# Semaphore wait counts of the TensorE epilogue in the chunked RWKV-7 stage

A Trainium2 kernel in raw Bass, reviewed for correctness before it was run.

## The reference

~~~python
import numpy as np
import jax
import jax.numpy as jnp
from jax import lax
D_MODEL = 1024
BATCH = 1
SEQ = 2048
DEPTH = 1
GRID_W = 64
CTX_LEN = 256
RET_HEAD_DIM = 128
RET_WIDTH = D_MODEL // 2
RET_HEADS = RET_WIDTH // RET_HEAD_DIM
RET_CHUNK = 128
RET_EPS = 1e-5
ROPE_BASE = 10000.0
RWKV_HEAD_DIM = 64
RWKV_WIDTH = D_MODEL // 2
RWKV_HEADS = RWKV_WIDTH // RWKV_HEAD_DIM
DECAY_LORA = 64
ICLR_LORA = 64
GATE_LORA = 128
RWKV_EPS = 64e-5
N_EXPERTS = 16
EXPERT_FF = 1024
CAPACITY_FACTOR = 2
N_MOD = 6
NORM_EPS = 1e-6
STATE_SIZES = (RET_WIDTH, RET_WIDTH, RWKV_WIDTH, RWKV_WIDTH, DECAY_LORA, ICLR_LORA)
QUERY_SIZES = (RET_WIDTH, RET_WIDTH, RWKV_WIDTH, GATE_LORA, 2 * D_MODEL)
STATE_COLS = sum(STATE_SIZES)
IN_COLS = STATE_COLS + sum(QUERY_SIZES)
SHIFT_STATE_COLS = 2 * RWKV_WIDTH + DECAY_LORA + ICLR_LORA
SHIFT_QUERY_COLS = RWKV_WIDTH + GATE_LORA
SHIFT_COLS = SHIFT_STATE_COLS + SHIFT_QUERY_COLS
kernel_name = 'hybrid_retention_rwkv7_ecmoe_dit_layer'
def _split(z, sizes):
    offs = np.cumsum((0,) + tuple(sizes))
    return [z[..., int(offs[i]):int(offs[i + 1])] for i in range(len(sizes))]
def _ident(a):
    return a
def _flip(a):
    return a[:, ::-1]
def _heads(a, dim):
    return a.reshape(a.shape[:-1] + (a.shape[-1] // dim, dim))
def _rmsnorm(x, g):
    xf = x.astype(jnp.float32)
    y = xf * lax.rsqrt(jnp.mean(xf * xf, axis=-1, keepdims=True) + NORM_EPS)
    return (y * g.astype(jnp.float32)).astype(x.dtype)
def _head_norm(x, eps):
    xf = x.astype(jnp.float32)
    mu = jnp.mean(xf, axis=-1, keepdims=True)
    var = jnp.mean(jnp.square(xf - mu), axis=-1, keepdims=True)
    y = (xf - mu) * lax.rsqrt(var + eps)
    return y.reshape(y.shape[:-2] + (-1,))
def _rope_2d(x):
    n = x.shape[1]
    t = jnp.arange(n)
    half = x.shape[-1] // 2
    nfreq = half // 2
    inv = ROPE_BASE ** (-jnp.arange(nfreq, dtype=jnp.float32) / nfreq)
    ang = jnp.concatenate([(t // GRID_W).astype(jnp.float32)[:, None] * inv,
                           (t % GRID_W).astype(jnp.float32)[:, None] * inv], axis=-1)
    cos = jnp.cos(ang)[None, :, None, :].astype(x.dtype)
    sin = jnp.sin(ang)[None, :, None, :].astype(x.dtype)
    x1, x2 = x[..., :half], x[..., half:]
    return jnp.concatenate([x1 * cos - x2 * sin, x1 * sin + x2 * cos], axis=-1)
def _centred_shift(p, mu):
    prev = jnp.pad(p[:, :-1], ((0, 0), (1, 0), (0, 0)))
    nxt = jnp.pad(p[:, 1:], ((0, 0), (0, 1), (0, 0)))
    return p + mu[0] * (prev - p) + mu[1] * (nxt - p)
def _retention_chunkwise(q, k, v, log_gamma, r0):
    b, t, h, _ = q.shape
    dv = v.shape[-1]
    n_chunks = t // RET_CHUNK
    lg = log_gamma.astype(jnp.float32)
    pos = jnp.arange(RET_CHUNK, dtype=jnp.float32)
    diff = pos[:, None] - pos[None, :]
    intra = jnp.where(diff >= 0, jnp.exp(lg[:, None, None] * jnp.maximum(diff, 0.0)), 0.0)
    cross = jnp.exp(lg[None, :] * (pos[:, None] + 1.0))
    tail = jnp.exp(lg[None, :] * (RET_CHUNK - 1.0 - pos[:, None]))
    chunk_decay = jnp.exp(lg * RET_CHUNK)
    def to_chunks(a):
        a = a.astype(jnp.float32).reshape(b, n_chunks, RET_CHUNK, h, a.shape[-1])
        return jnp.moveaxis(a, 1, 0)
    def step(r, xs):
        qc, kc, vc = xs
        s = jnp.einsum('bihd,bjhd->bhij', qc, kc) * intra
        o = (jnp.einsum('bhij,bjhe->bihe', s, vc)
             + jnp.einsum('bihd,bhde->bihe', qc, r) * cross[None, :, :, None])
        r = r * chunk_decay[None, :, None, None] + jnp.einsum('bjhd,bjhe->bhde', kc * tail[None, :, :, None], vc)
        return r, o
    r_final, o = lax.scan(step, r0.astype(jnp.float32), (to_chunks(q), to_chunks(k), to_chunks(v)))
    o = jnp.moveaxis(o, 0, 1).reshape(b, t, h, dv)
    return o.astype(v.dtype), r_final
def _retention_final_state(k, v, log_gamma):
    t = k.shape[1]
    w = jnp.exp(log_gamma[None, :] * (t - 1.0 - jnp.arange(t, dtype=jnp.float32)[:, None]))
    return jnp.einsum('bjhd,bjhe->bhde', k.astype(jnp.float32) * w[None, :, :, None], v.astype(jnp.float32))
def _rwkv7_scan(s0, w, k, v, kk, a, r=None):
    seq = [w, k, v, kk, a] + ([] if r is None else [r])
    xs = tuple(jnp.moveaxis(t.astype(jnp.float32), 1, 0) for t in seq)
    def step(s, xt):
        wt, kt, vt, kkt, at = xt[:5]
        sa = jnp.einsum('bhvk,bhk->bhv', s, -kkt)
        s = (s * wt[:, :, None, :] + sa[..., None] * (kkt * at)[:, :, None, :]
             + vt[..., None] * kt[:, :, None, :])
        if r is None:
            return s, None
        return s, jnp.einsum('bhvk,bhk->bhv', s, xt[5])
    s, ys = lax.scan(step, s0, xs)
    if r is None:
        return s, None
    return s, jnp.moveaxis(ys, 0, 1).astype(v.dtype)
def _side_state(h, lp, latent):
    z = h @ lp['w_in'][:, :STATE_COLS]
    ret_k, ret_v = _split(z[..., :2 * RET_WIDTH], (RET_WIDTH, RET_WIDTH))
    zr = _centred_shift(z[..., 2 * RET_WIDTH:], lp['rwkv_mu'][:, :SHIFT_STATE_COLS])
    k, v, wd, ad = _split(zr, (RWKV_WIDTH, RWKV_WIDTH, DECAY_LORA, ICLR_LORA))
    ret_k = _heads(ret_k, RET_HEAD_DIM) * (RET_HEAD_DIM ** -0.5)
    if latent:
        ret_k = _rope_2d(ret_k)
    kk = _heads(k * lp['rwkv_k_k'], RWKV_HEAD_DIM).astype(jnp.float32)
    kk = kk * lax.rsqrt(jnp.sum(kk * kk, axis=-1, keepdims=True) + 1e-12)
    u = lp['rwkv_w0'][:, None, None, :] + jnp.einsum('btr,drc->dbtc', jnp.tanh(wd), lp['rwkv_w2'])
    w = jnp.exp(-jnp.exp(-jax.nn.softplus(-u.astype(jnp.float32)) - 0.5))
    a = jax.nn.sigmoid(lp['rwkv_a0'][:, None, None, :] + jnp.einsum('btr,drc->dbtc', ad, lp['rwkv_a2']))
    k_dir = k[None] * (1.0 + (a - 1.0) * lp['rwkv_k_a'])
    return {'ret_k': ret_k, 'ret_v': _heads(ret_v, RET_HEAD_DIM), 'kk': kk,
            'w': _heads(w, RWKV_HEAD_DIM), 'a': _heads(a, RWKV_HEAD_DIM),
            'k': _heads(k_dir, RWKV_HEAD_DIM), 'v': _heads(v, RWKV_HEAD_DIM)}
def _side_query(h, lp, latent):
    z = h @ lp['w_in'][:, STATE_COLS:]
    ret_q, ret_g = _split(z[..., :2 * RET_WIDTH], (RET_WIDTH, RET_WIDTH))
    zr = _centred_shift(z[..., 2 * RET_WIDTH:2 * RET_WIDTH + SHIFT_QUERY_COLS], lp['rwkv_mu'][:, SHIFT_STATE_COLS:])
    r, gd = _split(zr, (RWKV_WIDTH, GATE_LORA))
    merge = z[..., 2 * RET_WIDTH + SHIFT_QUERY_COLS:]
    ret_q = _heads(ret_q, RET_HEAD_DIM)
    if latent:
        ret_q = _rope_2d(ret_q)
    return {'ret_q': ret_q, 'ret_g': ret_g, 'r': _heads(r, RWKV_HEAD_DIM),
            'rwkv_g': jax.nn.sigmoid(gd) @ lp['rwkv_g2'], 'merge': jax.nn.sigmoid(merge)}
def _branch_merge(ret_o, rwkv_o, st, qu, lp):
    dt = qu['ret_g'].dtype
    y_ret = (jax.nn.silu(qu['ret_g']) * (_head_norm(ret_o, RET_EPS) * lp['ret_gn_g']).astype(dt)) @ lp['w_br_ret']
    r_k = lp['rwkv_r_k'].reshape(RWKV_HEADS, RWKV_HEAD_DIM)
    bonus = jnp.sum(qu['r'][None] * st['k'] * r_k, axis=-1, keepdims=True).sum(0) * st['v']
    y_rw = (_head_norm(rwkv_o, RWKV_EPS) * lp['rwkv_ln_g'] + lp['rwkv_ln_b']).astype(dt)
    y_rw = ((y_rw + bonus.reshape(bonus.shape[:-2] + (-1,))) * qu['rwkv_g']) @ lp['w_br_rwkv']
    g_ret, g_rw = jnp.split(qu['merge'], 2, axis=-1)
    return (g_ret * y_ret + g_rw * y_rw) @ lp['w_out']
def _token_mixer(h_lat, h_ctx, lp, ctx_out):
    st_l = _side_state(h_lat, lp, True)
    qu_l = _side_query(h_lat, lp, True)
    st_c = _side_state(h_ctx, lp, False)
    qu_c = _side_query(h_ctx, lp, False) if ctx_out else None
    log_gamma = -jnp.exp(lp['ret_log_decay'].astype(jnp.float32))
    b = h_lat.shape[0]
    zero_ret = jnp.zeros((b, RET_HEADS, RET_HEAD_DIM, RET_HEAD_DIM), jnp.float32)
    zero_rw = jnp.zeros((b, RWKV_HEADS, RWKV_HEAD_DIM, RWKV_HEAD_DIM), jnp.float32)
    ret_l, rw_l, ret_c, rw_c = [], [], [], []
    for d, f in enumerate((_ident, _flip)):
        if ctx_out:
            o, r_state = _retention_chunkwise(f(qu_c['ret_q']), f(st_c['ret_k']), f(st_c['ret_v']), log_gamma[d], zero_ret)
            ret_c.append(f(o))
        else:
            r_state = _retention_final_state(f(st_c['ret_k']), f(st_c['ret_v']), log_gamma[d])
        o, _ = _retention_chunkwise(f(qu_l['ret_q']), f(st_l['ret_k']), f(st_l['ret_v']), log_gamma[d], r_state)
        ret_l.append(f(o))
        s_state, o = _rwkv7_scan(zero_rw, f(st_c['w'][d]), f(st_c['k'][d]), f(st_c['v']), f(st_c['kk']),
                                 f(st_c['a'][d]), f(qu_c['r']) if ctx_out else None)
        if ctx_out:
            rw_c.append(f(o))
        _, o = _rwkv7_scan(s_state, f(st_l['w'][d]), f(st_l['k'][d]), f(st_l['v']), f(st_l['kk']),
                           f(st_l['a'][d]), f(qu_l['r']))
        rw_l.append(f(o))
    y_lat = _branch_merge(ret_l[0] + ret_l[1], rw_l[0] + rw_l[1], st_l, qu_l, lp)
    y_ctx = _branch_merge(ret_c[0] + ret_c[1], rw_c[0] + rw_c[1], st_c, qu_c, lp) if ctx_out else None
    return y_lat, y_ctx
def _expert_choice_ffn(h, w_router, w_gate, w_up, w_down):
    b, n, d = h.shape
    cap = CAPACITY_FACTOR * n // N_EXPERTS
    aff = jax.nn.softmax((h @ w_router).astype(jnp.float32), axis=-1)
    gate, idx = lax.top_k(jnp.swapaxes(aff, 1, 2), cap)
    xg = jax.vmap(lambda hb, ib: hb[ib])(h, idx)
    hid = jax.nn.silu(jnp.einsum('becd,edf->becf', xg, w_gate)) * jnp.einsum('becd,edf->becf', xg, w_up)
    out = jnp.einsum('becf,efd->becd', hid, w_down) * gate[..., None].astype(h.dtype)
    return jax.vmap(lambda ob, ib: jnp.zeros((n, d), ob.dtype).at[ib.reshape(-1)].add(ob.reshape(-1, d)))(out, idx)
def setup_inputs(seed: int = 0) -> dict:
    key = jax.random.key(seed)
    ks = iter(jax.random.split(key, 32))
    f32 = jnp.float32
    def nrm(shape, scale):
        return scale * jax.random.normal(next(ks), shape, f32)
    L, D = DEPTH, D_MODEL
    ret_init = jnp.log(-jnp.log1p(-(2.0 ** (-5.0 - jnp.arange(RET_HEADS, dtype=f32)))))
    return {
        'x': nrm((BATCH, SEQ, D), 1.0),
        'c': nrm((BATCH, D), 1.0),
        'ctx': nrm((BATCH, CTX_LEN, D), 1.0),
        'c_ctx': nrm((D,), 1.0),
        'w_mod': nrm((L, D, N_MOD * D), 0.5 * D ** -0.5),
        'b_mod': nrm((L, N_MOD * D), 0.02),
        'norm_g': 1.0 + nrm((L, 4, D), 0.05),
        'w_in': nrm((L, D, IN_COLS), D ** -0.5),
        'ret_log_decay': ret_init[None, None, :] + nrm((L, 2, RET_HEADS), 0.1),
        'ret_gn_g': 1.0 + nrm((L, RET_WIDTH), 0.05),
        'rwkv_mu': jax.random.uniform(next(ks), (L, 2, SHIFT_COLS), f32, 0.0, 0.5),
        'rwkv_k_k': 0.85 + nrm((L, RWKV_WIDTH), 0.05),
        'rwkv_k_a': 1.0 + nrm((L, RWKV_WIDTH), 0.05),
        'rwkv_r_k': nrm((L, RWKV_WIDTH), 0.1),
        'rwkv_w0': jax.random.uniform(next(ks), (L, 2, RWKV_WIDTH), f32, -6.0, 0.0),
        'rwkv_w2': nrm((L, 2, DECAY_LORA, RWKV_WIDTH), 0.5 * DECAY_LORA ** -0.5),
        'rwkv_a0': nrm((L, 2, RWKV_WIDTH), 0.1),
        'rwkv_a2': nrm((L, 2, ICLR_LORA, RWKV_WIDTH), ICLR_LORA ** -0.5),
        'rwkv_g2': nrm((L, GATE_LORA, RWKV_WIDTH), GATE_LORA ** -0.5),
        'rwkv_ln_g': 1.0 + nrm((L, RWKV_WIDTH), 0.05),
        'rwkv_ln_b': nrm((L, RWKV_WIDTH), 0.02),
        'w_br_ret': nrm((L, RET_WIDTH, D), RET_WIDTH ** -0.5),
        'w_br_rwkv': nrm((L, RWKV_WIDTH, D), RWKV_WIDTH ** -0.5),
        'w_out': nrm((L, D, D), D ** -0.5),
        'w_router': nrm((L, D, N_EXPERTS), D ** -0.5),
        'w_gate': nrm((L, N_EXPERTS, D, EXPERT_FF), D ** -0.5),
        'w_up': nrm((L, N_EXPERTS, D, EXPERT_FF), D ** -0.5),
        'w_down': nrm((L, N_EXPERTS, EXPERT_FF, D), EXPERT_FF ** -0.5),
    }
def reference(x, c, ctx, c_ctx, w_mod, b_mod, norm_g, w_in, ret_log_decay, ret_gn_g, rwkv_mu,
              rwkv_k_k, rwkv_k_a, rwkv_r_k, rwkv_w0, rwkv_w2, rwkv_a0, rwkv_a2, rwkv_g2,
              rwkv_ln_g, rwkv_ln_b, w_br_ret, w_br_rwkv, w_out, w_router, w_gate, w_up, w_down):
    for l in range(DEPTH):
        last = l == DEPTH - 1
        lp = {'w_in': w_in[l], 'ret_log_decay': ret_log_decay[l], 'ret_gn_g': ret_gn_g[l],
              'rwkv_mu': rwkv_mu[l], 'rwkv_k_k': rwkv_k_k[l], 'rwkv_k_a': rwkv_k_a[l], 'rwkv_r_k': rwkv_r_k[l],
              'rwkv_w0': rwkv_w0[l], 'rwkv_w2': rwkv_w2[l], 'rwkv_a0': rwkv_a0[l], 'rwkv_a2': rwkv_a2[l],
              'rwkv_g2': rwkv_g2[l], 'rwkv_ln_g': rwkv_ln_g[l], 'rwkv_ln_b': rwkv_ln_b[l],
              'w_br_ret': w_br_ret[l], 'w_br_rwkv': w_br_rwkv[l], 'w_out': w_out[l]}
        ng = norm_g[l]
        sh1, sc1, g1, sh2, sc2, g2 = jnp.split((jax.nn.silu(c) @ w_mod[l] + b_mod[l])[:, None, :], N_MOD, axis=-1)
        csh1, csc1, cg1, csh2, csc2, cg2 = jnp.split(jax.nn.silu(c_ctx) @ w_mod[l] + b_mod[l], N_MOD, axis=-1)
        h_lat = _rmsnorm(x, ng[0]) * (1.0 + sc1) + sh1
        h_ctx = _rmsnorm(ctx, ng[0]) * (1.0 + csc1) + csh1
        y_lat, y_ctx = _token_mixer(h_lat, h_ctx, lp, not last)
        x = x + g1 * _rmsnorm(y_lat, ng[1])
        h2 = _rmsnorm(x, ng[2]) * (1.0 + sc2) + sh2
        x = x + g2 * _rmsnorm(_expert_choice_ffn(h2, w_router[l], w_gate[l], w_up[l], w_down[l]), ng[3])
        if not last:
            ctx = ctx + cg1 * _rmsnorm(y_ctx, ng[1])
            hc2 = _rmsnorm(ctx, ng[2]) * (1.0 + csc2) + csh2
            ctx = ctx + cg2 * _rmsnorm(_expert_choice_ffn(hc2, w_router[l], w_gate[l], w_up[l], w_down[l]), ng[3])
    return x
_drawn_inputs = setup_inputs
def setup_inputs(seed=0):
    import zlib
    import numpy as np
    out = dict(_drawn_inputs(seed))
    spreads = {}
    factors = {'rwkv_ln_b': 7.867, 'rwkv_a0': 3.592, 'rwkv_w2': 2.667}
    for name, (base, spread) in spreads.items():
        noise = np.random.default_rng([zlib.crc32(name.encode()), seed]).standard_normal(out[name].shape)
        drawn = base * np.exp(spread * noise) if base else spread * noise
        out[name] = jnp.asarray(drawn.astype(out[name].dtype))
    for name, factor in factors.items():
        out[name] = (out[name] * factor).astype(out[name].dtype)
    return out
~~~

## The kernel before

This version deadlocked:

~~~text
DeadlockException: Deadlock detected!
simulate(): machine quiescent with 5 timeline(s) still parked — deadlock:
  core 0 I-3899: parked on SemWait { wait: SyncWait { sync_type: semaphore, id: 154, ant_name: Some("rwc__yc"), wait_mode: sem_ge_imm, wait_value: Some(38), wait_reg: None }, receive_overhead_ns: 0 }
  core 0 I-4341: parked on SemWait { wait: SyncWait { sync_type: semaphore, id: 116, ant_name: Some("rwc__rhm"), wait_mode: sem_ge_imm, wait_value: Some(38), wait_reg: None }, receive_overhead_ns: 4 }
  core 0 I-4723: parked on SemWait { wait: SyncWait { sync_type: semaphore, id: 114, ant_name: Some("rwc__em"), wait_mode: sem_ge_imm, wait_value: Some(74), wait_reg: None }, receive_overhead_ns: 11 }
  core 0 I-5737: parked on SemWait { wait: SyncWait { sync_type: semaphore, id: 144, ant_name: Some("rwc__sgu"), wait_mode: sem_ge_imm, wait_value: Some(39), wait_reg: None }, receive_overhead_ns: 12 }
  core 0 I-5837: parked on SemWait { wait: SyncWait { sync_type: semaphore, id: 96, ant_name: Some("barrier_Pool_Activation_PE_DVE_SP_gather"), wait_mode: sem_ge_imm, wait_value: Some(4), wait_reg: None }, receive_overhead_ns: 8 }
  The program has branches, so an instruction said to be still to come may never run.
  Core 0: PE is stuck at I-5737 (EventSemaphore, just before kernel.py:810): rwc__sgu (Sem144) is 38 and must be >= 39. Everything found on this core that adds to it has run; ACT I-4211 (Activation, kernel.py:506) is the last in program order.
[cut]
~~~

Parts that the change does not touch are left out, as marked.

~~~python
from contextlib import ExitStack
import numpy as np
import concourse.bass as bass
from concourse import mybir
F32 = mybir.dt.float32
F32R = mybir.dt.float32r
BF16 = mybir.dt.bfloat16
I32 = mybir.dt.int32
U32 = mybir.dt.uint32
ALU = mybir.AluOpType
ACT = mybir.ActivationFunctionType
AX = mybir.AxisListType
P = 128
D = 1024
KT = D // P
CTX, LAT = 256, 2048
TOK = CTX + LAT
NT = TOK // P
CT = CTX // P
RH, RD = 4, 128
WH, WD = 8, 64
HALF = 512
NE, CAP, FF = 16, 256, 1024
MOD = 6 * D
EPS = 1e-6
RET_EPS, RWKV_EPS = 1e-5, 64e-5
DEC = float(np.exp(-0.5))
ds = bass.ds
Z_RK, Z_RV, Z_K, Z_V, Z_WA, Z_GD, Z_RQ, Z_R, Z_RG, Z_MG = 0, 4, 8, 12, 16, 17, 18, 22, 26, 30
NZ = 46
START = 1
class Room:
# ... lines 33 to 43 left out
    def sb(self, name, shape, dt=F32):
        return self.stack.enter_context(self.nc.sbuf_tensor(f"{self.tag}__{name}", list(shape), dt))
    def ps(self, name, shape, dt=F32):
        return self.stack.enter_context(self.nc.psum_tensor(f"{self.tag}__{name}", list(shape), dt))
    def sem(self, name, start=None):
        self.sems.append((self.nc.alloc_semaphore(f"{self.tag}__{name}"), self.start if start is None else start))
# ... lines 50 to 70 left out
def projection(nc, T):
    EARLY = 2 * D // 256
    LATE = 4 * D // 256
# ... lines 74 to 153 left out
def rwkv_channels(nc, T):
    W = TOK + 1
    SEGS = [(0, CTX, 0), (CTX + 1, W, CTX)]
    with Room(nc, "rch", start=0) as room:
# ... lines 158 to 164 left out
        X = [sb(f"X{u}", [P, W + 2]) for u in range(3)]
        Y = [sb(f"Y{u}", [P, W]) for u in range(2)]
# ... lines 167 to 182 left out
        BL = [(512 * b, min(512, W - 512 * b)) for b in range(5)]
        zT = T["zT"].rearrange("(n p) t -> n p t", p=P)
        tiled = {n: T[n].rearrange("(n p) t -> n p t", p=P) for n in ("kS", "kkn", "kka", "vS", "rS", "rrk", "gT")}
        JOBS = [("wa", 0, Z_WA, 8), ("gd", 0, Z_GD, 13)]
# ... lines 187 to 340 left out
def rwkv_chunks(nc, T):
    C = P
    NG, GH = 2, 4
    LEV = 6
    with Room(nc, "rwc") as room:
# ... lines 346 to 362 left out
        AR = [sb(f"AR{d}", [P, 4, 2, C]) for d in range(2)]
        beta, kappa = [sb(n, [P, 4, C]) for n in ("beta", "kappa")]
        BK = [sb(f"BK{d}", [P, WH, 4, C]) for d in range(2)]
# ... lines 366 to 368 left out
        R, U = sb("R", [P, HALF]), sb("U", [P, HALF])
        H = [sb(f"H{d}", [P, 4, WD]) for d in range(2)]
# ... lines 371 to 375 left out
        XB, TP, TTP = [[room.ps(f"{n}{g}", [P, 512]) for g in range(NG)] for n in ("XB", "TP", "TTP")]
        PB = [room.ps(f"PB{u}", [P, 512]) for u in range(2)]
        MB = (XB, PB, XB, TTP)
# ... lines 379 to 381 left out
        N = dict(um=1, am=1, m1=4, trm=3, bonm=1, t0m=2, xm=12, tm=12, ttm=12, em=2, gm=6, rhm=1, y1m=1, uum=1, ym=1, sm=1,
                 m1d=8, xb0=2, tt0=2, xd=12, ed=2, gd=6, hadd=1, hup=2,
                 scan=1, kd1=1, dd=1, kd2=1, dd2=1, bd=1, fld=1, dld=1, betad=1, kappad=1,
                 atb=2, tbc=12, ttc=10, t32=2, tt32=2, sgu=1, asg=1, eal=1, erho=1, ebk=1, fex=1, trc=3, bonc=1,
                 rhc=1, uc=1, yc=1, al=1, rho=1, bonp=1, imt=2)
        S = {n: sem(n) for n in N}
        y_out, b_out = sem("y_out"), sem("b_out")
        block = room.block()
        NLD = 8
# ... lines 391 to 397 left out
        def _(sp):
# ... lines 399 to 414 left out
            READERS = (("am", 1), ("kd1", 1), ("kd2", 1), ("bd", 1), ("al", 1), ("rho", 1), ("bonp", 1), ("trm", 3))
# ... lines 416 to 496 left out
        def _(act):
# ... lines 498 to 502 left out
            def rates(d, at, ahead):
                act.wait_ge(S["um"], at("um", 1, ahead) + START)
                act.wait_ge(S["dd2"], at("dd2", 0, ahead) + START)
                act.activation(sg[:, :, :], f4(PB[0]), ACT.Sigmoid).then_inc(S["sgu"], 1)
                act.wait_ge(S["am"], at("am", 1, ahead) + START)
                act.wait_ge(S["bd"], at("bd", 0, ahead) + START)
                act.activation(av[:, :, :], f4(PB[1]), ACT.Sigmoid).then_inc(S["asg"], 1)
            def scales(d):
                return (D, DEC, D2, -DEC) if d == 0 else (D2, -DEC, D, DEC)
# ... lines 512 to 550 left out
            def copies(l, at):
# ... lines 552 to 557 left out
                if l:
                    for g in range(NG):
                        act.wait_ge(S["ttm"], at("ttm", 2 * (l - 1) + g + 1) + START)
                        cp(TTb[:, g, :, :], f4(TTP[g]), "ttc")
            def right_side(at):
                act.wait_ge(S["rhm"], at("rhm", 1) + START)
                act.wait_ge(S["uum"], at("uum") + START)
# ... lines 565 to 573 left out
            def body(i, d, at):
# ... lines 575 to 577 left out
                copies(1, at)
                right_side(at)
                copies(2, at)
                copies(3, at)
# ... lines 582 to 599 left out
            def epilogue(at):
                right_side(at)
                solved(at)
                outputs(at)
            halves(act, prologue, body, epilogue)
        @block.vector
        def _(ve):
            tt = ve.tensor_tensor
            ve.wait_ge(const_ok, 4 + START)
            def running(d, at, ahead):
                ve.wait_ge(S["sgu"], at("sgu", 1, ahead) + START)
                ve.wait_ge(S["dld"], at("dld", 0, ahead) + START)
                ve.wait_ge(S["fld"], at("fld", 0, ahead) + START)
                ve.tensor_tensor_scan(L[:, :, :].rearrange("p q t -> p (q t)"), scanm[:, :, :].rearrange("p q t -> p (q t)"),
                                      sg[:, :, :].rearrange("p q t -> p (q t)"), 0.0, ALU.mult, ALU.add).then_inc(S["scan"], 1)
            def key1(d, at, ahead):
                ve.wait_ge(S["asg"], at("asg", 1, ahead) + START)
                ve.wait_ge(S["bonp"], at("bonp", 0, ahead) + START)
                ve.scalar_tensor_tensor(kd[:, :, :], av[:, :, :], -1.0, ld[d]["kka"][:, :, :], ALU.add, ALU.mult).then_inc(S["kd1"], 1)
# ... lines 619 to 629 left out
            def removal(d, at, ahead):
                ve.scalar_tensor_tensor(bb[:, :, :], av[:, :, :], -1.0, ld[d]["kkn"][:, :, :], ALU.mult, ALU.mult).then_inc(S["bd"], 1)
            def carried(d, at, ahead):
                enter, leave = (L[:, :, 63], D[:, :, C - 1]) if d == 0 else (D[:, :, C - 1], L[:, :, 63])
                ve.wait_ge(S["dld"], at("dld", 0, ahead) + START)
                ve.wait_ge(S["fex"], at("fex", 0, ahead) + START)
                tt(fl[:, :], enter, dl[d][:, :], ALU.add).then_inc(S["fld"], 1)
                ve.wait_ge(S["fld"], at("fld", 1, ahead) + START)
                ve.tensor_copy(dl[d][:, :], leave).then_inc(S["dld"], 1)
            def scaled(d, at, ahead):
                ve.wait_ge(S["ebk"], at("ebk", 1, ahead) + START)
                ve.wait_ge(S["bd"], at("bd", 1, ahead) + START)
                ve.wait_ge(S["trm"], at("trm", 0, ahead) + START)
                tt(beta[:, :, :], bb[:, :, :], e_bk[:, :, :], ALU.mult).then_inc(S["betad"], 1)
                tt(kappa[:, :, :], kd[:, :, :], e_bk[:, :, :], ALU.mult).then_inc(S["kappad"], 1)
            def masked(q, d, at, ahead):
                ve.wait_ge(S["m1"], at("m1", q + 1, ahead) + START)
                for o in range(2):
                    tt(BK[d][:, 2 * q + o, :, :], f4(MB[q][o]), quad[:, d, :, :], ALU.mult).then_inc(S["m1d"], 1)
            def seeds(g, d, at, ahead):
                ve.wait_ge(S["atb"], at("atb", g + 1, ahead) + START)
                tt(Xb[:, g, :, :], ATb[:, g, :, :], firstb[:, d, None, :].to_broadcast([P, GH, C]), ALU.mult).then_inc(S["xb0"], 1)
                ve.wait_ge(S["xb0"], at("xb0", g + 1, ahead) + START)
                tt(TTb[:, g, :, :], Xb[:, g, :, :], identb[:, None, :].to_broadcast([P, GH, C]), ALU.add).then_inc(S["tt0"], 1)
            def starts(d, at, ahead, state=None):
                masked(0, d, at, ahead)
                masked(1, d, at, ahead)
                if state:
                    state()
                masked(2, d, at, ahead)
                seeds(0, d, at, ahead)
                masked(3, d, at, ahead)
                seeds(1, d, at, ahead)
            def levels(l, d, at):
                for g in range(NG):
                    ve.wait_ge(S["xm"], at("xm", 2 * l + g + 1) + START)
                    tt(Xb[:, g, :, :], f4(XB[g]), level[:, d, l, None, :].to_broadcast([P, GH, C]), ALU.mult).then_inc(S["xd"], 1)
            def errors(g, at):
                ve.wait_ge(S["em"], at("em", g + 1) + START)
                ve.wait_ge(S["imt"], at("imt") + START)
                tt(Er[:, g, :, :], f4(PB[1]), ImT[:, g, :, :], ALU.add).then_inc(S["ed"], 1)
            def refine(r, g, at):
                ve.wait_ge(S["gm"], at("gm", 2 * r + g + 1) + START)
                tt(Gr[:, g, :, :], f4(PB[1]), TT32[:, g, :, :], ALU.add).then_inc(S["gd"], 1)
            def prologue(at):
                for part in (running, key1, centred, key2, exclusive, removal, carried, scaled):
                    part(0, at, 0)
                starts(0, at, 0)
            def body(i, d, at):
                e = 1 - d
                def state():
                    ve.wait_ge(S["sm"], at("sm", 1) + START)
                    ve.wait_ge(S["fex"], at("fex", 1, 1) + START)
                    hb = Hb[e][:, :, :, :]
                    for o in range(2):
                        r = slice(64 * o, 64 * o + 64)
                        ins = tt(H[e][r, :, :], TP[0][r, 0:256].rearrange("p (q c) -> p q c", q=4), hb[r, :, o, :], ALU.add)
                    ins.then_inc(S["hadd"], 1)
                levels(0, d, at)
                running(e, at, 1)
                key1(e, at, 1)
                levels(1, d, at)
                errors(0, at)
                errors(1, at)
                centred(e, at, 1)
                key2(e, at, 1)
                levels(2, d, at)
                refine(0, 0, at)
                exclusive(e, at, 1)
                removal(e, at, 1)
                refine(0, 1, at)
                levels(3, d, at)
                refine(1, 0, at)
                carried(e, at, 1)
                refine(1, 1, at)
                levels(4, d, at)
                refine(2, 0, at)
                refine(2, 1, at)
                scaled(e, at, 1)
                levels(5, d, at)
                starts(e, at, 1, state)
                ve.wait_ge(S["hadd"], at("hadd", 1) + START)
                for o in range(2):
                    r = slice(64 * o, 64 * o + 64)
                    tt(Hb[e][r, :, o, :], H[e][r, :, :], F[r, :, None].to_broadcast([64, 4, WD]), ALU.mult).then_inc(S["hup"], 1)
            def epilogue(at):
                for g in range(NG):
                    errors(g, at)
                for r in range(3):
                    for g in range(NG):
                        refine(r, g, at)
            halves(ve, prologue, body, epilogue)
        @block.tensor
        def _(pe):
            mm = pe.matmul
            pe.wait_ge(const_in, 16 * 14 + START)
            pe.wait_ge(const_ok, 4 + START)
            def low_rank(d, at, ahead, i):
                pe.wait_ge(lds[d], i * (16 * NLD) + 16 * NLD + START)
                if ahead:
                    pe.wait_ge(S["trc"], at("trc", 0, ahead) + START)
                for q in range(4):
                    m = mm(f4(PB[0])[:, q, :], w2[:, d, q * P:q * P + P], wS[d][:, :], start=True, stop=True)
                m.then_inc(S["um"], 1)
                if ahead:
                    pe.wait_ge(S["bonc"], at("bonc", 0, ahead) + START)
                for q in range(4):
                    m = mm(f4(PB[1])[:, q, :], a2[:, d, q * P:q * P + P], aS[d][:, :], start=True, stop=True)
                m.then_inc(S["am"], 1)
            def pairs(q, d, at, ahead):
                for n in ("betad", "kappad", "al", "rho"):
                    pe.wait_ge(S[n], at(n, 1, ahead) + START)
                if q == 0 and ahead:
                    pe.wait_ge(S["xd"], at("xd", 0, ahead) + START)
                if q == 1 and ahead:
                    pe.wait_ge(S["yc"], at("yc", 0, ahead) + START)
                    pe.wait_ge(S["uc"], at("uc", 0, ahead) + START)
                if q == 1 and not ahead:
                    pe.wait_ge(S["asg"], at("asg", 1) + START)
                if q == 2:
                    pe.wait_ge(S["m1d"], at("m1d", 2, ahead) + START)
                if q == 3 and ahead:
                    pe.wait_ge(S["tt32"], at("tt32", 0, ahead) + START)
                for j, src in enumerate((beta, kappa)):
                    for o in range(2):
                        r = slice(64 * o, 64 * o + 64)
                        m = mm(MB[q][o][:, 256 * j:256 * j + 256], src[r, q, :], AR[d][r, q, :, :].rearrange("p a c -> p (a c)"),
                               start=True, stop=True)
                m.then_inc(S["m1"], 1)
            def turn(d, at, ahead):
                for j, src in enumerate((beta, kappa, ld[d]["vS"])):
                    if j < 2:
                        pe.wait_ge(S["m1d"], at("m1d", 3 + j, ahead) + START)
                    else:
                        pe.wait_ge(S["trc"], at("trc", 1, ahead) + START)
                    for q in range(4):
                        m = pe.transpose(f4(PB[j % 2])[:, q, :], src[:, q, :], ident[:, :])
                    m.then_inc(S["trm"], 1)
                pe.wait_ge(S["trc"], at("trc", 2, ahead) + START)
                pe.wait_ge(S["bonp"], at("bonp", 1, ahead) + START)
                for q in range(4):
                    m = mm(PB[1][:, 2 * q:2 * q + 2], bon[:, q, :], ones2[:, :], start=True, stop=True)
                m.then_inc(S["bonm"], 1)
            def prologue(at):
                low_rank(0, at, 0, 0)
                for q in range(4):
                    pairs(q, 0, at, 0)
                turn(0, at, 0)
            def inverse_seed(at):
                pe.wait_ge(S["hadd"], at("hadd") + START)
                pe.wait_ge(S["t32"], at("t32") + START)
                for g in range(NG):
                    pe.wait_ge(S["tt0"], at("tt0", g + 1) + START)
                    for h in range(GH):
                        mm(f4(TP[g])[:, h, :], TTb[:, g, h, :], identb[:, :], start=(h == 0), stop=False, skip_group_check=True)
                    pe.wait_ge(S["m1d"], at("m1d", 8) + START)
                    mm(TTP[g][:, :], identb[:, :], TTb[:, g, :, :].rearrange("p h c -> p (h c)"), start=True, stop=False,
                       skip_group_check=True).then_inc(S["t0m"], 1)
            def couple(l, at):
                for g in range(NG):
                    pe.wait_ge(S["tbc"], at("tbc", 2 * l + g + 1) + START)
                    for h in range(GH):
                        m = mm(f4(XB[g])[:, h, :], ATb[:, g, h, :], Tb[:, g, h, :], start=True, stop=True)
                    m.then_inc(S["xm"], 1)
            def double(l, at):
                for g in range(NG):
                    pe.wait_ge(S["xd"], at("xd", 2 * l + g + 1) + START)
                    if l:
                        pe.wait_ge(S["ttc"], at("ttc", 2 * (l - 1) + g + 1) + START)
                    for h in range(GH):
                        m = mm(f4(TP[g])[:, h, :], TTb[:, g, h, :], Xb[:, g, h, :], start=False, stop=l == LEV - 1, skip_group_check=True)
                    m.then_inc(S["tm"], 1)
                    for h in range(GH):
                        m = mm(f4(TTP[g])[:, h, :], Xb[:, g, h, :], TTb[:, g, h, :], start=False, stop=l == LEV - 1, skip_group_check=True)
                    m.then_inc(S["ttm"], 1)
            def right_side(e, at):
                pe.wait_ge(S["sgu"], at("sgu", 1, 1) + START)
                pe.wait_ge(S["hup"], at("hup") + START)
                pe.wait_ge(S["trc"], at("trc") + START)
                for q in range(4):
                    mm(f4(PB[0])[:, q, :], AR[e][:, q, 0, :], Hb[e][:, q, :, :].rearrange("p o c -> p (o c)"), start=(q == 0), stop=False,
                       skip_group_check=True)
                for n in range(WH):
                    m = mm(PB[0][:, WD * n:WD * n + WD], BK[e][:, n, 2, :], v_t[e][:, WD * n:WD * n + WD], start=False, stop=True,
                           skip_group_check=True)
                m.then_inc(S["rhm"], 1)
            def errors(g, e, at):
                if g == 0:
                    pe.wait_ge(S["asg"], at("asg", 1, 1) + START)
                    pe.wait_ge(S["t32"], at("t32") + START)
                else:
                    pe.wait_ge(S["ed"], at("ed", 1) + START)
                for h in range(GH):
                    m = mm(f4(PB[1])[:, h, :], BK[e][:, GH * g + h, 0, :], T32[:, g, h, :], start=True, stop=True)
                m.then_inc(S["em"], 1)
            def refine(r, g, at):
                if r == 0 and g == 0:
                    pe.wait_ge(S["ed"], at("ed", 2) + START)
                    pe.wait_ge(S["tt32"], at("tt32") + START)
                else:
                    pe.wait_ge(S["gd"], at("gd", 2 * r + g) + START)
                for h in range(GH):
                    m = mm(f4(PB[1])[:, h, :], Er[:, g, h, :], (Gr if r else TT32)[:, g, h, :], start=True, stop=True)
                m.then_inc(S["gm"], 1)
            def outputs1(e, at):
                pe.wait_ge(S["rhc"], at("rhc", 1) + START)
                for q in range(4):
                    mm(f4(PB[0])[:, q, :], Hb[e][:, q, :, :].rearrange("p o c -> p (o c)"), AR[e][:, q, 1, :], start=(q == 0), stop=False,
                       skip_group_check=True)
                for n in range(WH):
                    r = slice(64 * (n % 2), 64 * (n % 2) + 64)
                    m = mm(f4(PB[0])[r, n // 2, :], v_t[e][:, WD * n:WD * n + WD], BK[e][:, n, 3, :], start=False, stop=False,
                           skip_group_check=True)
                m.then_inc(S["y1m"], 1)
            def solve(at):
                pe.wait_ge(S["gd"], at("gd", 6) + START)
                for n in range(WH):
                    m = mm(PB[1][:, WD * n:WD * n + WD], Gr[:, n // GH, n % GH, :], R[:, WD * n:WD * n + WD], start=True, stop=True)
                m.then_inc(S["uum"], 1)
            def outputs2(e, at):
                pe.wait_ge(S["uc"], at("uc", 1) + START)
                for n in range(WH):
                    r = slice(64 * (n % 2), 64 * (n % 2) + 64)
                    m = mm(f4(PB[0])[r, n // 2, :], U[:, WD * n:WD * n + WD], BK[e][:, n, 1, :], start=False, stop=True,
                           skip_group_check=True)
                m.then_inc(S["ym"], 1)
            def state(e, at):
                pe.wait_ge(S["t32"], at("t32", 1) + START)
                for key, val in ((kappa_t, v_t[e]), (beta_t, U)):
                    for n in range(WH):
                        r, c = slice(64 * (n % 2), 64 * (n % 2) + 64), slice(WD * (n // 2), WD * (n // 2) + WD)
                        at_n = slice(WD * n, WD * n + WD)
                        m = mm(TP[0][r, c], key[e][:, at_n], val[:, at_n], start=(key is kappa_t and n < 2), stop=key is beta_t,
                               skip_group_check=True)
                m.then_inc(S["sm"], 1)
            def body(i, d, at):
                e = 1 - d
                inverse_seed(at)
                low_rank(e, at, 1, i + d)
                couple(0, at)
                double(0, at)
                couple(1, at)
                right_side(e, at)
                errors(0, e, at)
                double(1, at)
                errors(1, e, at)
                outputs1(e, at)
                for l in (2, 3, 4):
                    couple(l, at)
                    refine(l - 2, 0, at)
                    double(l, at)
                    refine(l - 2, 1, at)
                couple(5, at)
                solve(at)
                double(5, at)
                outputs2(e, at)
                pairs(0, e, at, 1)
                state(e, at)
                for q in range(1, 4):
                    pairs(q, e, at, 1)
                turn(e, at, 1)
            def epilogue(at):
                right_side(1, at)
                errors(0, 1, at)
                errors(1, 1, at)
                outputs1(1, at)
                for r in range(3):
                    for g in range(NG):
                        refine(r, g, at)
                solve(at)
                outputs2(1, at)
            halves(pe, prologue, body, epilogue)
def rwkv_output(nc, T):
    NL, B = LAT // P, 4
    with Room(nc, "rwo") as room:
        sb, sem = room.sb, room.sem
        ident, ln, eps = sb("ident", [P, P]), sb("ln", [P, 2, 4]), sb("eps", [P, 1])
        spread = sb("spread", [2 * WH, 4, P])
        y, v, g, w = [[sb(f"{n}{u}", s) for u in range(B)] for n, s in (
            ("y", [P, 2, 4, P]), ("v", [P, 4, P]), ("g", [P, 4, P]), ("w", [P, 4, P]))]
        b = [sb(f"b{u}", [P, 2, WH]) for u in range(B)]
        ys, yn, wn, wb, wg = [[sb(f"{n}{u}", [P, 4, P]) for u in range(2)] for n in ("ys", "yn", "wn", "wb", "wg")]
        bT = [sb(f"bT{u}", [2 * WH, P]) for u in range(2)]
        st6, mv, sd, rs, nm = [[sb(f"{n}{u}", s) for u in range(2)] for n, s in (
            ("st6", [P, WH, 6]), ("mv", [P, WH, 2]), ("sd", [P, WH]), ("rs", [P, WH]), ("nm", [P, WH]))]
        sp_, yp, bp = [[room.ps(f"{n}{u}", [P, 4, P]) for u in range(2)] for n in ("ysp", "yp", "bp")]
        bt = room.ps("bt", [P, 512])
        y_in, rows_in, w_out = [[sem(f"{n}{u}") for u in range(B)] for n in ("y_in", "rows_in", "w_out")]
        (const_in, eps_ok, ys_ok, s_turned, bn, aggr, rooted, rec, nm_ok, yn_ok, y_turned, bt_turned, bt_ok, b_spread, wn_ok, wb_ok, wg_ok, w_ok) = [
            sem(n) for n in ("const_in", "eps_ok", "ys_ok", "s_turned", "bn", "aggr", "rooted", "rec", "nm_ok", "yn_ok", "y_turned", "bt_turned",
                             "bt_ok", "b_spread", "wn_ok", "wb_ok", "wg_ok", "w_ok")]
        block = room.block()
        row = lambda t, n, lo=0: t[:, lo + n * P:lo + (n + 1) * P].rearrange("(q p) t -> p q t", p=P)
        @block.sync
        def _(sp):
            def load_y(n):
                for d in range(2):
                    sp.dma_start(y[n % B][:, d, :, :], row(T["y"][d], n, CTX)).then_inc(y_in[n % B], 16)
            def load(n):
                for d in range(2):
                    sp.dma_start(b[n % B][:, d, :], T["bonus"][d, CTX + n * P:CTX + (n + 1) * P, :]).then_inc(rows_in[n % B], 16)
                sp.dma_start(v[n % B][:, :, :], row(T["vS"], n, CTX)).then_inc(rows_in[n % B], 16)
                sp.dma_start(g[n % B][:, :, :], row(T["gT"], n)).then_inc(rows_in[n % B], 16)
            load_y(0)
            sp.dma_start(ident[:, :], T["ident"]).then_inc(const_in, 16)
            sp.dma_start(spread[:, :, :], T["spread"]).then_inc(const_in, 16)
            with nc.allow_non_contiguous_dma("channel parameters over partitions"):
                for j, n in enumerate(("rwkv_ln_g", "rwkv_ln_b")):
                    sp.dma_start(ln[:, j, :], T[n].rearrange("a (t p) -> p (a t)", p=P)).then_inc(const_in, 16)
            load(0)
            for n in range(1, B):
                load_y(n)
                load(n)
            for n in range(NL + 1):
                if n + B < NL:
                    sp.wait_ge(ys_ok, n + 1 + START)
                    load_y(n + B)
                if n:
                    sp.wait_ge(w_ok, n + START)
                    sp.dma_start(row(T["ywT"], n - 1), w[(n - 1) % B][:, :, :]).then_inc(w_out[(n - 1) % B], 16)
                    if n - 1 + B < NL:
                        load(n - 1 + B)
            for u in range(B):
                sp.wait_ge(w_out[u], 16 * (NL // B) + START)
        @block.gpsimd
        def _(gp):
            for n in range(NL):
                u = n % 2
                gp.wait_ge(wn_ok, n + 1 + START)
                gp.wait_ge(wb_ok, n + 1 + START)
                if n >= 2:
                    gp.wait_ge(w_ok, n - 1 + START)
                gp.tensor_tensor(wg[u][:, :, :], wn[u][:, :, :], wb[u][:, :, :], ALU.add).then_inc(wg_ok, 1)
                gp.wait_ge(wg_ok, n + 1 + START)
                if n >= B:
                    gp.wait_ge(w_out[n % B], 16 * (n // B) + START)
                gp.tensor_tensor(w[n % B][:, :, :], wg[u][:, :, :], g[n % B][:, :, :], ALU.mult).then_inc(w_ok, 1)
        @block.vector
        def _(ve):
            ve.memset(eps[:, :], RWKV_EPS).then_inc(eps_ok, 1)
            def both(n):
                ve.wait_ge(y_in[n % B], 32 * (n // B + 1) + START)
                if n >= 2:
                    ve.wait_ge(s_turned, n - 1 + START)
                ve.tensor_tensor(ys[n % 2][:, :, :], y[n % B][:, 0, :, :], y[n % B][:, 1, :, :], ALU.add).then_inc(ys_ok, 1)
            def bonus(n):
                u = n % 2
                ve.wait_ge(b_spread, n + 1 + START)
                if n >= 2:
                    ve.wait_ge(wg_ok, n - 1 + START)
                ve.tensor_tensor(wb[u][:, :, :], bp[u][:, :, :], v[n % B][:, :, :], ALU.mult).then_inc(wb_ok, 1)
            both(0)
            for n in range(NL):
                u = n % 2
                if n + 1 < NL:
                    both(n + 1)
                ve.wait_ge(s_turned, n + 1 + START)
                if n >= 2:
                    ve.wait_ge(aggr, n - 1 + START)
                yt = sp_[u][:, :, :].rearrange("p q (o c) -> p (q o) c", o=2)
                for h in range(WH):
                    ins = ve.bn_stats(st6[u][:, h, :], yt[:, h, :])
                ins.then_inc(bn, 1)
                ve.wait_ge(bn, n + 1 + START)
                if n >= 2:
                    ve.wait_ge(rooted, n - 1 + START)
                    ve.wait_ge(nm_ok, n - 1 + START)
                for h in range(WH):
                    ins = ve.bn_aggr(mv[u][:, h, :], st6[u][:, h, :])
                ins.then_inc(aggr, 1)
                if n:
                    bonus(n - 1)
                ve.wait_ge(rooted, n + 1 + START)
                if n >= 2:
                    ve.wait_ge(yn_ok, n - 1 + START)
                ve.reciprocal(rs[u][:, :], sd[u][:, :]).then_inc(rec, 1)
                ve.wait_ge(rec, n + 1 + START)
                ve.scalar_tensor_tensor(nm[u][:, :], mv[u][:, :, 0], -1.0, rs[u][:, :], ALU.mult, ALU.mult).then_inc(nm_ok, 1)
            bonus(NL - 1)
        @block.scalar
        def _(act):
            act.wait_ge(const_in, 64 + START)
            act.wait_ge(eps_ok, 1 + START)
            def bonus_rows(n):
                act.wait_ge(bt_turned, n + 1 + START)
                if n >= 2:
                    act.wait_ge(b_spread, n - 1 + START)
                act.activation(bT[n % 2][:, :], bt[0:2 * WH, 0:P], ACT.Copy).then_inc(bt_ok, 1)
            def weighted(n):
                u = n % 2
                act.wait_ge(y_turned, n + 1 + START)
                if n >= 2:
                    act.wait_ge(wg_ok, n - 1 + START)
                for q in range(4):
                    ins = act.activation(wn[u][:, q, :], yp[u][:, q, :], ACT.Identity, scale=ln[:, 0, q:q + 1], bias=ln[:, 1, q:q + 1])
                ins.then_inc(wn_ok, 1)
            for n in range(NL):
                u = n % 2
                act.wait_ge(aggr, n + 1 + START)
                if n >= 2:
                    act.wait_ge(rec, n - 1 + START)
                act.activation(sd[u][:, :], mv[u][:, :, 1], ACT.Sqrt, bias=eps[:, :]).then_inc(rooted, 1)
                bonus_rows(n)
                act.wait_ge(nm_ok, n + 1 + START)
                if n >= 2:
                    act.wait_ge(y_turned, n - 1 + START)
                yt = sp_[u][:, :, :].rearrange("p q (o c) -> p (q o) c", o=2)
                yo = yn[u][:, :, :].rearrange("p q (o c) -> p (q o) c", o=2)
                for h in range(WH):
                    ins = act.activation(yo[:, h, :], yt[:, h, :], ACT.Identity, scale=rs[u][:, h:h + 1], bias=nm[u][:, h:h + 1])
                ins.then_inc(yn_ok, 1)
                if n:
                    weighted(n - 1)
            weighted(NL - 1)
        @block.tensor
        def _(pe):
            pe.wait_ge(const_in, 64 + START)
            def turn_sum(n):
                pe.wait_ge(ys_ok, n + 1 + START)
                if n >= 2:
                    pe.wait_ge(yn_ok, n - 1 + START)
                for q in range(4):
                    t = pe.transpose(sp_[n % 2][:, q, :], ys[n % 2][:, q, :], ident[:, :])
                t.then_inc(s_turned, 1)
            def turn_bonus(n):
                pe.wait_ge(rows_in[n % B], 64 * (n // B + 1) + START)
                if n:
                    pe.wait_ge(bt_ok, n + START)
                pe.transpose(bt[0:2 * WH, 0:P], b[n % B][:, :, :].rearrange("p d h -> p (d h)"), ident[:, :]).then_inc(bt_turned, 1)
            turn_sum(0)
            turn_bonus(0)
            for n in range(NL):
                u = n % 2
                if n + 1 < NL:
                    turn_sum(n + 1)
                pe.wait_ge(bt_ok, n + 1 + START)
                if n >= 2:
                    pe.wait_ge(wb_ok, n - 1 + START)
                for q in range(4):
                    t = pe.matmul(bp[u][:, q, :], spread[:, q, :], bT[u][:, :], start=True, stop=True)
# ... lines 1070 to 1078 left out
def branch_products(nc, T):
    W, NB, NM, NS, NG = 512, LAT // 512, KT, 4, 4
# ... lines 1081 to 1200 left out
def mixer_output(nc, T):
    NL, NW = LAT // P, 6
# ... lines 1203 to 1444 left out
def choose(nc, T):
    SEG = LAT // 8
    ROUNDS = 15
    HI, LO, NF = 32, 8, 5
    MAGIC = 1.5 * 2.0 ** 23
    with Room(nc, "cho") as room:
        sb, sem = room.sb, room.sem
        A = sb("A", [P, SEG])
# ... lines 1453 to 1620 left out
def experts(nc, T):
    NC, W = 6, 512
    ALL = NE * NC
    ZEROED = 8 * (LAT // P)
# ... lines 1625 to 1835 left out
def output(nc, T):
    NL, B, W = LAT // (2 * P), 4, 2
# ... lines 1838 to 1906 left out
def norm_rows(nc, T, ident, pick, rowmod, scale, biasT, cond, hT):
    NX, KA = 3, 6
    EARLY, LATE = 2 * D // 256, 4 * D // 256
# ... lines 1910 to 2039 left out
def project(nc, T, hT):
    with Room(nc, "zp") as r2:
# ... lines 2042 to 2049 left out
        BLOCKS = [(0, CTX)] + [(CTX + 512 * b, 512) for b in range(4)]
        RUNS = [(0, 18, 0, ACT.Copy), (18, 8, 1, ACT.Copy), (26, 4, 1, ACT.Silu), (30, 16, 1, ACT.Sigmoid)]
# ... lines 2052 to 2118 left out
def retention(nc, T):
    C, NB = P, 8
    KS = RD ** -0.5
    LAST = NT - 1
# ... lines 2123 to 2557 left out
def shape_constants():
# ... lines 2559 to 2563 left out
    out["cosT"] = np.tile(np.cos(ang).T, (2, 1)).astype(f)
    out["sinT"] = np.tile(np.sin(ang).T, (2, 1)).astype(f)
# ... lines 2566 to 2579 left out
    out["pick2"] = np.tile(np.eye(32, 2, dtype=f), (4, 1))
    out["pick16"] = np.tile(np.eye(32, NE, dtype=f), (4, 1))
# ... lines 2582 to 2587 left out
    out["ident2"] = np.tile(np.eye(64, dtype=f), (2, 1))
# ... lines 2589 to 2599 left out
    out["iota"] = np.tile(np.arange(CAP, dtype=f), (P, 1))
    out["bits"] = np.tile(np.arange(1, 4, dtype=np.int32)[None, :] << np.arange(28, -1, -2, dtype=np.int32)[:, None], (P, 1, 1))
# ... lines 2602 to 2606 left out
INPUTS = ("c", "c_ctx", "b_mod", "norm_g", "ret_log_decay", "ret_gn_g", "rwkv_mu", "rwkv_k_k", "rwkv_k_a", "rwkv_r_k", "rwkv_w0",
          "rwkv_w2", "rwkv_a0", "rwkv_a2", "rwkv_g2", "rwkv_ln_g", "rwkv_ln_b", "w_br_ret", "w_br_rwkv", "w_out", "w_router")
SCRATCH = {"mod_rows": [2, MOD], "zT": [NZ * P, TOK], "kS": [HALF, TOK], "kkn": [HALF, TOK], "kka": [HALF, TOK], "vS": [HALF, TOK],
# ... lines 2610 to 2627 left out
STAGES = (projection, rwkv_channels, rwkv_chunks, retention, rwkv_output,
          branch_products, mixer_output, choose, experts, output)
def build(nc, arrays):
    T = {n: nc.dram_tensor(f"in_{n}", list(v.shape), I32 if v.dtype == np.int32 else F32, kind="ExternalInput").ap()
         for n, v in arrays.items()}
    for n, shape in SCRATCH.items():
        T[n] = nc.dram_tensor(f"s_{n}", shape, F32).ap()
    T["slots"] = nc.dram_tensor("s_slots", [NE, CAP], I32).ap()
    T["out"] = nc.dram_tensor("out", [LAT, D], F32, kind="ExternalOutput").ap()
# ... lines 2637 to 2648 left out
~~~

## The change

The chunk pipeline prepares the next step, inverts the current one and finishes the previous one in each body. After the last body an epilogue finishes the last step. `right_side` and `errors` now take an `ahead` argument, so a body still waits for the sigmoid copies of its own `low_rank` products. The epilogue, which issues no `low_rank`, waits only for the copies that already exist, so the pipeline can drain and the stage can end.

~~~diff
--- before.py
+++ after.py
@@ -801,10 +801,10 @@
                     m.then_inc(S["tm"], 1)
                     for h in range(GH):
                         m = mm(f4(TTP[g])[:, h, :], Xb[:, g, h, :], TTb[:, g, h, :], start=False, stop=l == LEV - 1, skip_group_check=True)
                     m.then_inc(S["ttm"], 1)
-            def right_side(e, at):
-                pe.wait_ge(S["sgu"], at("sgu", 1, 1) + START)
+            def right_side(e, at, ahead=1):
+                pe.wait_ge(S["sgu"], at("sgu", 1, ahead) + START)
                 pe.wait_ge(S["hup"], at("hup") + START)
                 pe.wait_ge(S["trc"], at("trc") + START)
                 for q in range(4):
                     mm(f4(PB[0])[:, q, :], AR[e][:, q, 0, :], Hb[e][:, q, :, :].rearrange("p o c -> p (o c)"), start=(q == 0), stop=False,
@@ -812,11 +812,11 @@
                 for n in range(WH):
                     m = mm(PB[0][:, WD * n:WD * n + WD], BK[e][:, n, 2, :], v_t[e][:, WD * n:WD * n + WD], start=False, stop=True,
                            skip_group_check=True)
                 m.then_inc(S["rhm"], 1)
-            def errors(g, e, at):
+            def errors(g, e, at, ahead=1):
                 if g == 0:
-                    pe.wait_ge(S["asg"], at("asg", 1, 1) + START)
+                    pe.wait_ge(S["asg"], at("asg", 1, ahead) + START)
                     pe.wait_ge(S["t32"], at("t32") + START)
                 else:
                     pe.wait_ge(S["ed"], at("ed", 1) + START)
                 for h in range(GH):
@@ -888,11 +888,11 @@
                 for q in range(1, 4):
                     pairs(q, e, at, 1)
                 turn(e, at, 1)
             def epilogue(at):
-                right_side(1, at)
-                errors(0, 1, at)
-                errors(1, 1, at)
+                right_side(1, at, 0)
+                errors(0, 1, at, 0)
+                errors(1, 1, at, 0)
                 outputs1(1, at)
                 for r in range(3):
                     for g in range(NG):
                         refine(r, g, at)
~~~

## The check

The check is the build for the chip, then a run in the instruction-level simulator with its race detector on. The run must end, and the outputs must be finite and agree with the reference within bounds. The ways it can end:

A. it passes
B. a data race: two accesses to the same memory (SBUF, PSUM or DRAM) that nothing orders, a PSUM bank conflict among them
C. a semaphore race: a wait that different increments can meet, or an increment or clear that is not ordered with a wait and can change what the wait sees
D. deadlock or hang: instructions wait on each other for ever, whether the build finds the cycle, the simulator stops, or the run times out
E. NaN or inf turns up in an output or on the way
F. wrong values: finite, but they differ from the reference by more than the check allows
G. a read of memory that was never written or still holds another tile's data, or an access out of bounds
H. the build refuses the kernel: no space, an operand or instruction that the hardware rules do not allow, or a check of the builder such as low-precision accumulation
I. the chip stops the program with an error

## The review, before the run

**Index in the epilogue.** The old hang needed `sgu` >= 39, which is index 36 + ahead 1 + 1 + START. It stood at 38, so there were 37 increments: the prologue plus 36 bodies. With `ahead=0` the waits on `sgu` and `asg` become 38, and body 35 has already met both. The other parked waits fit one epilogue: `rhm` 38, `em` 74, `yc` 38.

**Remaining epilogue counts.**
- `hup` needs 73 and gets 72 + 1.
- `t32` needs 73 and gets 72 + 1. `tt32` is the same.
- `em`/`ed`, `gm`/`gd`, `rhc`, `uum` and `uc` alternate between PE and its consumers as they do in a body.

No second deadlock shows.

**Operands.** The epilogue reads `AR[1]`, `BK[1]`, `v_t[1]` and `Hb[1]` for step 35. Body 35 prepares direction 0, so these buffers are not being rewritten. `T32` and `TT32` are complete under their waits.

**PSUM banks inside a body.** These orders close:
- `low_rank` waits `trc` at 3(s+1) before it writes PB[0], and `bonc` at s+1 before it writes PB[1].
- `right_side` then waits `sgu`, and `errors(0)` waits `asg`, before each reuses its bank.
- `pairs(1)` waits `yc` and `uc`; `turn` waits `m1d` 3 and 4, then `trc`.
- XB, TP and TTP are covered by `xd`, `hadd`, `t32`, `tt32`, `tbc`, `ttc` and `m1d` 2 and 8.

`start=(q == 0)` in `right_side` clears the bank once. The later groups overwrite and then accumulate, so the flags are sound.

**PSUM banks across the body-to-epilogue edge.** This place deserves the least trust. The last PE work of body 35 is `turn(e, at, 1)`:
- It transposes `vS` into `f4(PB[j % 2])` with j = 2, which is PB[0]. Its reader makes the third `trc` increment, evidently the ACT copy into `v_t[0]`.
- It then writes `bonm` into PB[1], read under `bonc`.

All 37 turns bring `trc` to 3·37 + 1 = 112. The last wait inside `turn` is `at("trc", 2, ahead) + START` = 108 + 2 + 1 = 111, so it does not cover the third copy. The epilogue's `right_side` waits `at("trc") + START` = 109, which is weaker still. It then writes all of PB[0].

In a body, `low_rank` closes this gap: its wait at 3(s+1), followed by `sgu` one step ahead, proves that the bank is free. The epilogue has no `low_rank`. `sgu` >= 38 was met early in body 35, before this turn, so it says nothing about the copy.

PB[1] has the same hole. `bonc` ends at 38. The last PE wait on it, in body 35's `low_rank`, asked for 37. Epilogue `errors(0, 1, at, 0)` waits `asg` >= 38 and `t32` >= 73. Both precede the turn: `pairs(3)` already waits `tt32` before `turn` issues, and `asg` belongs to the earlier `low_rank`. Then it writes the whole bank.

**Possible indirect order.** `hup` follows `seeds(1)`, which waits the second `atb` from ACT. Were both the third `trc` copy and the `bonc` copy placed before that `atb` on ACT, `hup` would order them. Those ACT lines are not shown. `bonm` is the last PE product of a body and itself waits two `trc` copies, so putting `bonc` ahead of the `atb` that feeds the next inverse is unlikely. Timing may keep the `PB[1]` accesses apart, but no semaphore does. The Trainium skill's "PSUM — Partial Sum Buffer" says a TensorE write and a ScalarE read of one bank and quadrant must be semaphore-guarded, since the hardware does not arbitrate.

**Numerics and shapes.** The change touches neither, nor any slot or dtype.

A 0.20, B 0.67, C 0.02, D 0.04, E 0.02, F 0.03, G 0.01, H 0.01, I 0.00

Forecast: B

## The result

The version failed with a data race.

~~~text
PsumBankConflict: PSUM bank conflict (core 0): PE WRITE(rwc__PB1) and the earlier Activation READ(rwc__PB1) both use PSUM bank 7, partitions 0-31, and nothing orders them: the earlier instruction is Activation instruction #1954 and engine PE is only synchronized with Activation instructions through #1953. Two engines may not access one 2048-byte PSUM bank within the same 32-partition quadrant at the same time, reads included and whether or not their bytes overlap (here partitions 0-127 on Activation and 0-127 on PE): the bank is one single-ported RAM per partition and the hardware does not arbitrate. On trn2 the NEFF runs to completion and NRT reports TRAINIUM_NC_ERROR_TYPE_PSUM_COLLISION (NRT_EXEC_COMPLETED_WITH_ERR, code 1004), a colliding read can return corrupted data and a colliding Activation or DVE write is mostly dropped; measured for every pairing of a PE write, an Activation read or write and a DVE read or write in one block, clean across quadrants and across banks. Order the two with a semaphore wait, or put them on different banks. (neuron-cc's scheduler fences such pairs, in a pass concourse does not run; Tile serializes the accesses to each PSUM bank.)
Prior Instruction I-4337 : ACT Activation wait:S[rwc__b_out]>=R[Activation_tmp_4334] out=[dt.float32@rwc__bo_set:[[8, 128], [1, 8]]] in=[dt.float32@rwc__PB1_set:[[512, 128], [1, 8]], 0, 1, 0] func=ActivationFunctionType.Copy  update:S[rwc__bonc]++1
Current Instruction I-5752 :  PE Matmult wait:S[rwc__t32]>=73 out=[dt.float32@rwc__PB1_set:[[512, 128], [1, 128]]] in=[dt.float32@rwc__T32_set:[[1024, 128], [1, 128]], dt.float32@rwc__BK1_set:[[4096, 128], [1, 128]]] start_tensor_calc=True stop_tensor_calc=True tile_size=(128, 128) tile_position=(0, 0) 
~~~

## The repair

A later version passed the same check. Against the failing version:

~~~diff
--- before.py
+++ after.py
@@ -883,18 +883,20 @@
                 solve(at)
                 double(5, at)
                 outputs2(e, at)
                 pairs(0, e, at, 1)
                 state(e, at)
                 for q in range(1, 4):
                     pairs(q, e, at, 1)
                 turn(e, at, 1)
             def epilogue(at):
+                pe.wait_ge(S["trc"], at("trc", 3) + START)
+                pe.wait_ge(S["bonc"], at("bonc", 1) + START)
                 right_side(1, at, 0)
                 errors(0, 1, at, 0)
                 errors(1, 1, at, 0)
                 outputs1(1, at)
                 for r in range(3):
                     for g in range(NG):
                         refine(r, g, at)
                 solve(at)
                 outputs2(1, at)
~~~

## Why

**The fault.** The reported pair is I-4337, an Activation copy of eight columns of `PB[1]` that increments `bonc`, and I-5752, a PE matmul into `PB[1]` that reads `T32` and `BK1` and waits for `t32` to reach 73. The matmul is the first one in `errors(0, 1, at, 0)` in the epilogue. Its inputs match `mm(f4(PB[1])[:, h, :], BK[e][:, GH * g + h, 0, :], T32[:, g, h, :], ...)` with e = 1, and 73 is `at("t32") + START` = 2·36 + 1 for the epilogue's index 36.

**Which copy it is.** The prologue and 36 bodies make 37 calls of `turn`, so `bonc` ends at 37 + START = 38. The last PE wait on it before the epilogue is in `low_rank` of body 35. It is `at("bonc", 0, ahead) + START` = 36 + 1 = 37, which covers the first 36 copies. The 37th copy reads what `turn(e, at, 1)` of body 35 put into `PB[1]` with `bon` and `ones2`, and PE waits for it nowhere.

**Why bodies are safe and the epilogue is not.** In a body, `low_rank` comes before `right_side` and `errors`. It waits `bonc`, refills `PB[1]`, and `errors(0)` then waits `asg` one step ahead, so the chain reaches back to the copy.

The epilogue has no `low_rank`. Its new wait is `at("asg", 1, 0) + START` = 36 + 1 + 1 = 38, the same number that body 35 had already waited for, so it adds no order. The `t32` wait did not order the pair either. The message says PE knows Activation only through #1953, while the copy is #1954.

The version before had the same gap, but PE stopped earlier, at the `sgu` wait of `right_side`. The change replaced waits that could never be met by waits already met, and nothing took over the work of `low_rank`.

**The repair.** `pe.wait_ge(S["bonc"], at("bonc", 1) + START)` asks for 36 + 1 + 1 = 38, the full count. The 37th copy has then finished before `errors(0)` writes `PB[1]`. This is a real order, so it cures the fault and does not merely quiet the check.

The wait cannot stall on PE itself, since `turn` of body 35 stands before it in PE's code. The repaired version passed.

`pe.wait_ge(S["trc"], at("trc", 3) + START)` asks for 108 + 3 + 1 = 112, the count of all 111 copies plus START. It guards `PB[0]`, which `turn` last filled with `vS` and which `right_side` overwrites. It does not bear directly on the reported pair.

**What is not settled.**
- Whether `PB[0]` was also open. `right_side` precedes `errors` on PE and no conflict was reported for it. If the third `trc` copy comes before the `bonc` copy on Activation, the "through #1953" in the message means that it was ordered by the time of the reported matmul, perhaps through `hup` and `atb`; whether it was ordered before the earlier `right_side` the message does not say. Those Activation lines are left out.
- Whether the `bonc` wait alone would pass: not run.
- What made #1953 known to PE.

## On a chip

It can do harm. The Trainium skill's "PSUM — Partial Sum Buffer" says that a TensorE write and a ScalarE read of one bank and quadrant at the same time raise `PSUM_COLLISION`, end the run with status 1004 and mostly spoil the read. Whether the two accesses overlap in time on a chip is not run. Body 35's `turn` prepares a 37th step where 18 tiles in two directions make 36, so whether a spoiled bonus value would reach an output is not settled.

## The review in hindsight

The forecast was right, and so was the place. The deciding step was to ask what closes `PB[1]` in a body ("The epilogue has no `low_rank`") and to count `bonc`: it ends at 38, while body 35's `low_rank` "asked for 37". The tool names that copy and that matmul.

It also weighed the indirect path through `hup` and `atb` and judged that `bonc` would fall outside it. The message, with PE synchronized only through #1953, agrees as far as `bonc` goes.

There are two flaws. It treated `PB[0]` and `PB[1]` as equally open, and led with `PB[0]`. The run reported only `PB[1]`, although `right_side` writes `PB[0]` earlier in PE's code, so the `PB[0]` half is unproven.

It also said that `t32` >= 73 precedes the turn because `pairs(3)` waits `tt32`. These are two semaphores. Body 35's `state` waits `at("t32", 1) + START` = 72, so no earlier PE wait on `t32` itself asks for 73, and whether the `tt32` wait implies it depends on lines left out. The conclusion stood, because the `t32` wait did not order the pair.

## What to carry to other kernels

When a pipeline's epilogue leaves out a stage, list every wait that stage performed for the steps after it: it may have been the only one that released a buffer or PSUM bank. After lowering a wait to cure a hang, check whether an earlier wait on the same engine already met the new number, since such a wait orders nothing new. For each PSUM bank, compare the final count of its last reader's semaphore with the largest count the next writer has waited for; here they were 38 and 37. A hang can hide a race in the code behind it.
